# Transformer stack with four gated feed-forward layers and three mixing stages

A Trainium2 kernel in raw Bass, and a series of changes to it. Each change is traced through the code, then its result is given.

The kernel keeps x in SBUF as KC chunks and runs ffn(0), mixing stage A, ffn(1), stage B, ffn(2), stage C and ffn(3). sp streams weight tiles into a ring of four slots. act and dve split each tile into a high part and a low part, and pe multiplies in three products per pair into PSUM banks. pool loads modulation weights into the two halves of ada_raw and fetches memx, the matrices and the positions for stages A and B. Each engine runs its own instruction stream, and counting semaphores order them; several counts are given a starting value by dve's opening memsets, so the first trips pass their waits.

## The inputs

The reference program's inputs, by name, type and shape:

~~~text
x: float32 [1, 512, 1024]
mem: float32 [1, 256, 1024]
positions: int32 [1, 512]
g_ffn1: float32 [1, 1024]
w_ffn1_gate: float32 [1, 1024, 2816]
w_ffn1_up: float32 [1, 1024, 2816]
w_ffn1_down: float32 [1, 2816, 1024]
g_mix: float32 [1, 1024]
w_in: float32 [1, 1024, 1536]
g_q: float32 [1, 64]
g_k: float32 [1, 64]
sinks: float32 [1, 8]
w_dw: float32 [1, 31, 256]
b_dw: float32 [1, 256]
g_conv_ln: float32 [1, 256]
b_conv_ln: float32 [1, 256]
g_mem: float32 [1, 1024]
w_mem_kv: float32 [1, 1024, 512]
g_mq: float32 [1, 64]
g_mk: float32 [1, 64]
w_out: float32 [1, 1024, 1024]
g_ffn2: float32 [1, 1024]
w_ffn2_gate: float32 [1, 1024, 2816]
w_ffn2_up: float32 [1, 1024, 2816]
w_ffn2_down: float32 [1, 2816, 1024]
c_2: float32 [1, 1024]
positions_2: int32 [1, 512]
ada_w_2: float32 [2, 1024, 6144]
ada_b_2: float32 [2, 6144]
norm1_g_2: float32 [2, 1024]
norm2_g_2: float32 [2, 1024]
attn_w_in_2: float32 [1, 1024, 2120]
attn_q_norm_g_2: float32 [1, 64]
attn_k_norm_g_2: float32 [1, 64]
idx_k_ln_g_2: float32 [1, 64]
idx_k_ln_b_2: float32 [1, 64]
attn_w_out_2: float32 [1, 1024, 1024]
conv_w_in_2: float32 [1, 1024, 3072]
conv_w_2: float32 [1, 3, 1024]
conv_w_out_2: float32 [1, 1024, 1024]
ffn_w_gate_2: float32 [2, 1024, 2816]
ffn_w_up_2: float32 [2, 1024, 2816]
ffn_w_down_2: float32 [2, 2816, 1024]
~~~

## The kernel

This version passes the check below. Parts that the changes do not touch are left out, as marked.

~~~python
from contextlib import ExitStack
import math
import numpy as np
import concourse.bass as bass
from concourse import mybir
ALU = mybir.AluOpType
ACT = mybir.ActivationFunctionType
F32 = mybir.dt.float32
F32R = mybir.dt.float32r
I32 = mybir.dt.int32
AX_X = mybir.AxisListType.X
P = 128
T = 512
D = 1024
KC = D // P
FF = 2816
FC = FF // P
M = 256
TT = T // P
MT = M // P
HD = 64
RING = 4
LEAD = 2
WT = KC * P
DOWN_CUTS = (0, 6, 12, 17, 22)
UP_JOBS = 2 * FC
DOWN_JOBS = 4 * KC
ADA = 512
ADA_STEPS = 2 * 6 * D // ADA
ADA_PER_FFN = 8
CONV_A = 31
CONV_B = 3
PAD_A = CONV_A - 1
PAD_B = CONV_B - 1
TOPK = 128
ROUNDS = TOPK // 8
EPS = 1e-6
SCALE = HD ** -0.5
MASKED = -1e30
TAKEN = -3e38
NO_SINK = -3e38
WI_SCALE = 8 ** -0.5 * HD ** -0.5
TWO_PI = 2 * math.pi
PI_A = 6.28125
PI_B = float(np.float32(np.round((TWO_PI - PI_A) * 2 ** 21) / 2 ** 21))
PI_C = float(np.float32(TWO_PI - PI_A - PI_B))
ROUNDER = 1.5 * 2 ** 23
PI_CLAMP = 3.1415925
COLS = {}
# ... lines 50 to 56 left out
NCOLS = _at
MATS = {"ident": (0, P), "heads": (P, P), "pair_a": (2 * P, P), "pair_b": (3 * P, P), "mask": (4 * P, 2 * P)}
NMATS = 6 * P
class Marks:
    def __init__(self, sem, keys):
        self.sem, self.keys, self.given = sem, list(keys), 0
        self.value = {k: n + 1 for n, k in enumerate(self.keys)}
        assert len(self.value) == len(self.keys)
    def at(self, key):
        assert self.keys[self.given] == key, (key, self.keys[self.given])
        self.given += 1
        return self.sem
def build(nc, A, out):
    ctx = ExitStack()
    with ctx:
        def sem(name):
            return ctx.enter_context(nc.semaphore(name))
        def keep(name, cols, dt=F32):
            return ctx.enter_context(nc.sbuf_tensor(name, [P, cols], dt))
# ... lines 76 to 96 left out
        ps = ctx.enter_context(nc.psum_tensor("ps", [P, 8 * T], F32))
        def stage_memory(wanted):
            with ExitStack() as s:
                return [s.enter_context(nc.sbuf_tensor(n, [P, c], dt)) for n, c, dt in wanted]
# ... lines 101 to 119 left out
        def bank(n):
            return ps[:, n * T:(n + 1) * T]
        def chunk(t, k, width=T):
            return t[:, k * width:(k + 1) * width]
        def col(name, n=0, count=1):
            at = COLS[name][0] + n
            return cols[:, at:at + count]
        def f32(ap):
            return ap.bitcast(F32)
        UNITS_A = [("win", j, b, half) for j in range(4) for b in range(TT) for half in range(2)]
        UNITS_A += [("mem", j, b, half) for j in range(2) for b in range(TT) for half in range(2)]
        UNITS_B = [("dsa", j, b, half) for j in range(8) for b in range(TT) for half in range(2)]
        TILES_A = ["vA", "kA", "qA0", "qA1", "qA2", "qA3", "g0", "a0", "g1", "a1", "mq0", "mq1",
                   "mk0", "mk1", "mv0", "mv1"]
        TILES_B = ["ki", "wi", "qi0", "qi1", "qi2", "qi3", "vB0", "vB1", "kB0", "kB1"] + [f"qB{t}" for t in range(8)]
# ... lines 135 to 141 left out
        JOBS = at
        WEIGHTS = {"outA": "w_out", "outB": "w_out_b", "outC": "w_out_c", "mixA": "w_mix", "mixB": "w_mix_b",
# ... lines 144 to 176 left out
        def has_norm(t):
            return t[:2] in ("kA", "qA", "mq", "mk", "kB", "qB", "ki")
        def has_rope(t):
            return t[:2] in ("kA", "qA", "kB", "qB", "ki", "qi")
        def is_token_major(t):
            return t[:2] in ("vA", "mv", "vB", "wi")
        HEADS = [t for t in TILES_A + TILES_B if has_norm(t) or has_rope(t)]
        NORMS = [t for t in HEADS if has_norm(t)]
        ROPES = [t for t in HEADS if has_rope(t)]
        def in_step_order(tiles, late):
            keyed = []
            for t in tiles:
                lists = TILES_A if t in TILES_A else TILES_B
                keyed.append((lists is TILES_B, lists.index(t) + (late if t == "ki" else 0), t))
            return [t for _, _, t in sorted(keyed, key=lambda k: k[:2])]
# ... lines 192 to 201 left out
        UNITS = UNITS_A + UNITS_B
# ... lines 203 to 211 left out
        GROUPS = [("win", j) for j in range(4)] + [("mem", j) for j in range(2)] + [("dsa", j) for j in range(8)]
        g_hi = Marks(sem("g_hi"), ["c0", "c1"] + GROUPS)
        g_lo = Marks(sem("g_lo"), ["c0", "c1"] + GROUPS)
        IDX = [(b, h) for b in range(1, TT) for h in range(8)]
# ... lines 216 to 218 left out
        TOPS = []
# ... lines 220 to 222 left out
        TAB = ["ang", "turns", "whole", "r1", "r2", "r3", "clamp"]
# ... lines 224 to 234 left out
        def after(eng, marks, key):
            eng.wait_ge(marks.sem, marks.value[key])
        def after_nth(eng, marks, n):
            if n >= 0:
                eng.wait_ge(marks.sem, n + 1)
        block = ctx.enter_context(nc.Block())
        @block.sync
        def _(sp):
            def load(first, i, step, src):
                slot, width = first % RING, src.shape[-1]
                sp.wait_ge(w_lo_done, i * step + (first + 1))
                sp.dma_start(w_raw[:, slot * WT:slot * WT + width], src).then_inc(w_in[slot], 16)
            def tile_of(w, n):
                return A[w][bass.ds(n, 1), :, :].rearrange("a p n -> (a p) n")
            def ffn(n):
                J = first_job[f"ffn{n}"]
                with sp.Fori(0, FC // 2) as i:
                    for s in range(4):
                        load(J + s, i, 4, tile_of(f"{('gate', 'up')[s % 2]}{n}", i * 2 + s // 2))
                with sp.Fori(0, KC) as j:
                    for s in range(4):
                        load(J + UP_JOBS + s, j, 4,
                             A[f"down{n}"][bass.ds(j, 1), :, DOWN_CUTS[s] * P:DOWN_CUTS[s + 1] * P]
                             .rearrange("a p n -> (a p) n"))
            def project(stage, count):
                J = first_job[stage]
                with sp.Fori(0, count // 4) as i:
                    for s in range(4):
                        load(J + s, i, 4, tile_of(WEIGHTS[stage], i * 4 + s))
            sp.dma_start(cols[:, :], A["cols"]).then_inc(consts_in, 16)
            for k in range(KC):
                sp.dma_start(chunk(x, k), A["x"][k]).then_inc(x_in, 16)
            ffn(0)
            project("mixA", len(TILES_A))
            project("outA", KC)
            ffn(1)
            J = first_job["mixB"]
            for t, name in enumerate(TILES_B):
                width = KC * 8 if name == "wi" else WT
                load(J + t, 0, 4, A["w_mix_b"][t, :, 0:width])
            project("outB", KC)
            ffn(2)
            project("mixC", 3 * KC)
            project("outC", KC)
            ffn(3)
            for j in range(KC):
                sp.wait_ge(x_done, 8 * 7 + j + 1)
                sp.dma_start(out[j], chunk(x, j)).then_inc(out_done, 16)
            sp.wait_ge(out_done, 16 * KC)
        @block.gpsimd
        def _(pool):
            def ada_load(n, piece):
                pool.wait_ge(ada_sum_done, n * 8 + (2 * piece + 2))
                src = A["ada_w"][bass.ds(n, 1), :, piece * 2 * ADA:(piece + 1) * 2 * ADA]
                pool.dma_start(ada_raw[:, (piece % 2) * 2 * ADA:(piece % 2 + 1) * 2 * ADA],
                             src.rearrange("a p n -> (a p) n")).then_inc(ada_in[piece % 2], 16)
            def ada_steps(n):
                with pool.Fori(n * ADA_PER_FFN, (n + 1) * ADA_PER_FFN) as a:
                    for piece in range(4):
                        ada_load(a, piece)
            ada_steps(0)
            pool.wait_ge(x_done, 16)
            pool.dma_start(memx[:, :], A["mem"]).then_inc(stage_in, 16)
            pool.dma_start(matsA[:, :], A["mats"]).then_inc(stage_in, 16)
            pool.dma_start(ropA[:, 0:T].bitcast(I32), A["positions"]).then_inc(stage_in, 16)
            ada_steps(1)
            pool.wait_ge(x_done, 32)
            pool.dma_start(matsB[:, :], A["mats"]).then_inc(stage_in, 16)
            pool.dma_start(ropB[:, 0:T].bitcast(I32), A["positions_2"]).then_inc(stage_in, 16)
            ada_steps(2)
        @block.tensor
        def _(pe):
            def product(ready, dest, pairs, first, last):
                for n, ((s_hi, s_lo), (m_hi, m_lo)) in enumerate(pairs):
                    if ready:
                        ready(n)
                    pe.matmul(dest, s_hi, m_hi, start=first and n == 0, stop=False)
                    pe.matmul(dest, s_hi, m_lo, start=False, stop=False)
                    mm = pe.matmul(dest, s_lo, m_hi, start=False, stop=last and n == len(pairs) - 1)
                return mm
            def weights(first, k, width=P):
                at = (first % RING) * WT + k * width
                return w_hi[:, at:at + width], w_lo[:, at:at + width]
            def take(first, i=0, step=4):
                pe.wait_ge(w_lo_done, i * step + (first + 1 + RING))
            def moving(k, lo=0, width=T):
                return h_hi[:, k * T + lo:k * T + lo + width], h_lo[:, k * T + lo:k * T + lo + width]
            def norm_total(n):
                pe.wait_ge(ss_done, 9 * (n + 1))
                pe.matmul(bank(6), ones[:, :], ssum[:, :], start=True, stop=True).then_inc(total_done, 1)
            def ffn(n):
                norm_total({0: 0, 1: 2, 2: 4, 3: 6}[n])
                J = first_job[f"ffn{n}"]
                N = {0: 0, 1: 2, 2: 4, 3: 6}[n]
                def up(i, modulation):
                    for s in range(4):
                        if s % 2 == 0:
                            pe.wait_ge(hid_done, i * 2 + (n * FC + s // 2 + 1))
                        take(J + s, i)
                        ready = (lambda k: pe.wait_ge(h_lo_done, N * KC + k + 1)) if s == 0 else None
                        product(ready, bank(s), [(weights(J + s, k), moving(k)) for k in range(KC)], True, True)\
                            .then_inc(job_done, 1)
                    if modulation:
                        a = i + n * ADA_PER_FFN
                        pe.wait_ge(ada_sum_done, a * 8 + 12)
                        pe.wait_ge(ada_done, a + 1)
                        for q in range(ADA // P):
                            mm = pe.matmul(bank(7)[:, q:q + 1], ada_sum[:, q * P:(q + 1) * P], ones[:, 0:1],
                                           start=True, stop=True)
                        mm.then_inc(ada_mm_done, 1)
                def down(i):
                    for s in range(8):
                        tile, part = s // 4, s % 4
                        js = J + UP_JOBS + s
                        if part == 0:
                            pe.wait_ge(hid_lo_done, (n + 1) * FC + 2)
                            pe.wait_ge(x_done, i * 2 + (8 * (2 * n + 1) + tile - 1))
                        take(js, i, 8)
                        c0, c1 = DOWN_CUTS[part], DOWN_CUTS[part + 1]
                        product(None, bank(4 + tile),
                                [(weights(js, c - c0), (chunk(hid_hi, c), chunk(hid_lo, c))) for c in range(c0, c1)],
                                part == 0, part == 3).then_inc(job_done, 1)
                if n < 3:
                    with pe.Fori(0, ADA_PER_FFN) as i:
                        up(i, True)
                with pe.Fori(ADA_PER_FFN if n < 3 else 0, FC // 2) as i:
                    up(i, False)
                with pe.Fori(0, KC // 2) as i:
                    down(i)
            def project(stage, r, ready_sem, ready, hi=h_hi, lo=h_lo):
                J = first_job[stage]
                with pe.Fori(0, KC // 4) as i:
                    for s in range(4):
                        if s == 0:
                            pe.wait_ge(ready_sem, ready)
                        pe.wait_ge(x_done, i * 4 + (8 * r + s - 3))
                        take(J + s, i)
                        product(None, bank(s), [(weights(J + s, k), (chunk(hi, k), chunk(lo, k))) for k in range(KC)],
                                True, True)\
                            .then_inc(job_done, 1)
# ... lines 375 to 384 left out
            def tile_job(tiles, stage, m, n_norm):
                t, js = tiles[m], first_job[stage] + m
                freed(tiles, m)
                take(js)
                ready = (lambda k: pe.wait_ge(h_lo_done, n_norm * KC + k + 1)) if m == 0 else None
                dest = bank(m % 4)
                if t[:2] in ("mk", "mv"):
# ... lines 392 to 409 left out
            def head_sum(t, mats):
                after(pe, h_sq, t)
                n = h_sq.value[t] - 1
                after_nth(pe, h_std, n - 1)
                W = M if t[:2] == "mk" else T
                pe.matmul(bank(4)[:, 0:W], mats[:, P:2 * P], (hsA if mats is matsA else hsB)[:, (n % 2) * T:(n % 2) * T + W],
                          start=True, stop=True).then_inc(h_sum.at(t), 1)
            def head_turn(t, mats, which, qn):
                after(pe, h_normed, t)
                n = h_rot.value[t] - 1
                after_nth(pe, h_sin, n - 1)
                at = MATS[which][0]
                pe.matmul(bank(5), mats[:, at:at + P], chunk(qn, n % 2), start=True, stop=True)\
                    .then_inc(h_rot.at(t), 1)
            def attention(units, sc, tr, pv):
                for u in range(len(units) + 3):
                    if u < len(units):
                        sc(units[u])
                    if 2 <= u < len(units) + 2:
                        tr(units[u - 2])
                    if u >= 3:
                        pv(units[u - 3])
            def unit_score(unit, q, k, n):
                U = UNITS.index(unit)
                after_nth(pe, u_masked, U - 2)
                pe.matmul(bank(U % 2)[:, 0:n], q, k, start=True, stop=True).then_inc(u_score.at(unit), 1)
            def unit_turn(unit, p, width, mats, n):
                U = UNITS.index(unit)
                after(pe, u_prob, unit)
                after_nth(pe, u_pt, U - 2)
                for c in range(n // P):
                    mm = pe.transpose(bank(2 + U % 2)[:, c * P:(c + 1) * P],
                                      p[:, (U % 3) * width + c * P:(U % 3) * width + (c + 1) * P], mats[:, 0:P])
                mm.then_inc(u_turned.at(unit), 1)
            def unit_values(unit, pT, width, vs):
                kind, j, b, half = unit
                U = UNITS.index(unit)
                after(pe, u_pt, unit)
                G = GROUPS.index((kind, j))
# ... lines 449 to 457 left out
            norm_total(1)
            pe.wait_ge(stage_in, 48)
            for m in range(len(TILES_A) + 2):
                if m < len(TILES_A):
# ... lines 462 to 486 left out
            def turnA(unit):
                unit_turn(unit, pA, M + 8, matsA, P if unit[0] == "win" and unit[2] == 0 else 2 * P)
# ... lines 489 to 502 left out
            norm_total(3)
            pe.wait_ge(stage_in, 80)
            for m in range(len(TILES_B) + 2):
                if m < len(TILES_B):
# ... lines 507 to 519 left out
                if 8 <= m <= 10:
# ... lines 521 to 524 left out
                    for h in range(8):
                        I = IDX.index((b, h))
                        after_nth(pe, i_relu, I - 2)
                        rows = slice((h % 2) * HD, (h % 2 + 1) * HD)
                        pe.matmul(bank(6 + I % 2)[:, 0:n], qi[rows, (h // 2) * T + b * P:(h // 2) * T + (b + 1) * P],
                                  ki[rows, 0:n], start=True, stop=True).then_inc(i_score.at((b, h)), 1)
            def scoreB(unit):
                _, j, b, half = unit
                rows = slice(half * HD, (half + 1) * HD)
                n = (b + 1) * P
                unit_score(unit, qB[rows, j * T + b * P:j * T + (b + 1) * P],
                           kB[rows, (j // 4) * T:(j // 4) * T + n], n)
            def turnB(unit):
                unit_turn(unit, pB, T, matsB, (unit[2] + 1) * P)
            def valuesB(unit):
                _, j, b, half = unit
                at = (j // 4) * P + half * HD
                unit_values(unit, pTB, T, [vB[:, (j // 4) * TT * P + q * P + half * HD:
                                              (j // 4) * TT * P + q * P + (half + 1) * HD] for q in range(b + 1)])
# ... lines 544 to 548 left out
            J = first_job["mixC"]
            role_done = (c_done, z_done, y_done)
            with pe.Fori(0, 2) as i:
                for q in range(12):
                    pe.wait_ge(role_done[(q - 4) % 3], i * 4 + ((q - 4) // 3 + 3))
                    take(J + q, i, 12)
                    ready = (lambda k: pe.wait_ge(h_lo_done, 5 * KC + k + 1)) if q == 0 else None
                    product(ready, bank(q % 4), [(weights(J + q, k), moving(k)) for k in range(KC)], True, True)\
                        .then_inc(job_done, 1)
            project("outC", 6, y_lo_done, KC + 2, y_hi, y_lo)
            ffn(3)
        @block.scalar
        def _(act):
            def split(first, i, step):
                slot = first % RING
                act.wait_ge(w_in[slot], i * (16 * step // RING) + 16 * (first // RING + 1))
                act.wait_ge(job_done, i * step + (first + 1))
                act.activation(chunk(w_hi, slot, WT), chunk(w_raw, slot, WT), ACT.Copy).then_inc(w_hi_done, 1)
            def lead(first, i=0, step=4):
                if first + LEAD < JOBS or step > 4:
                    split(first + LEAD, i, step)
            def square_x(r, j, parity):
                act.wait_ge(x_done, j + (8 * r + 1))
                if not (r == 0 and isinstance(j, int) and j == 0):
                    act.wait_ge(ss_done, j + 9 * r)
                act.activation(chunk(tmp, parity), x[:, bass.ds(j * T, T)], ACT.Square).then_inc(sq_done, 1)
            def norm(n, shift):
                act.wait_ge(total_done, n + 1)
                act.activation(chunk(tmp, 2), bank(6), ACT.Sqrt, bias=tiny[:, 0:1], scale=1.0 / D)\
                    .then_inc(std_done, 1)
                for k in range(KC):
                    act.wait_ge(normed, KC * n + k + 1)
                    act.activation(chunk(h_hi, k), chunk(tmp, k % 3), ACT.Identity, bias=shift[:, k:k + 1])\
                        .then_inc(h_hi_done, 1)
            def ffn(n, shift):
                norm({0: 0, 1: 2, 2: 4, 3: 6}[n], shift)
                J = first_job[f"ffn{n}"]
                def up(i):
                    for s in range(4):
                        lead(J + s, i)
                        u = s // 2
                        F = n * FC + u
                        if s % 2 == 0:
                            act.wait_ge(job_done, i * 4 + (J + s + 1 + RING))
                            act.wait_ge(hid_done, i * 2 + (F + 1))
                            act.activation(chunk(tmp, u), bank(s), ACT.Silu).then_inc(silu_done, 1)
                        else:
                            act.wait_ge(hid_done, i * 2 + (F + 3))
                            act.activation(hid_hi[:, bass.ds(i * (2 * T) + u * T, T)], chunk(tmp, 2 + u), ACT.Copy)\
                                .then_inc(hid_hi_done, 1)
                def down(i, last):
                    for s in range(8):
                        if not (last and s >= 8 - LEAD):
                            split(J + UP_JOBS + s + LEAD, i, 8)
                        if s % 4 == 3 and n < 3:
                            square_x(2 * n + 1, i * 2 + s // 4, s // 4)
                with act.Fori(0, FC // 2) as i:
                    up(i)
                if n < 3:
                    with act.Fori(0, KC // 2) as i:
                        down(i, False)
                else:
                    with act.Fori(0, KC // 2 - 1) as i:
                        down(i, False)
                    down(KC // 2 - 1, True)
            def project(stage, r):
                J = first_job[stage]
                with act.Fori(0, KC // 4) as i:
                    for s in range(4):
                        lead(J + s, i)
                        square_x(r, i * 4 + s, s % 2)
            def tables(which, rop, sin, cos):
                after(act, d_misc, (which, "clamp"))
                act.activation(sin[:, :], rop[:, 0:T], ACT.Sin).then_inc(a_misc.at((which, "sin")), 1)
                act.activation(rop[:, T:2 * T], rop[:, 0:T], ACT.Abs).then_inc(a_misc.at((which, "abs")), 1)
                after(act, a_misc, (which, "abs"))
                act.activation(cos[:, :], rop[:, T:2 * T], ACT.Sin, bias=tiny[:, 1:2], scale=-1.0)\
                    .then_inc(a_misc.at((which, "cos")), 1)
            def head_square(t, js, hs, src=None):
# ... lines 628 to 630 left out
                W = M if t[:2] == "mk" else T
# ... lines 632 to 634 left out
            def head_std(t, hr):
# ... lines 636 to 639 left out
                W = M if t[:2] == "mk" else T
                act.activation(hr[:, 0:W], bank(4)[:, 0:W], ACT.Sqrt, bias=tiny[:, 0:1], scale=1.0 / HD)\
                    .then_inc(h_std.at(t), 1)
            def exp_unit(unit, sm, p, width, n):
                U = UNITS.index(unit)
# ... lines 645 to 650 left out
            def keep_turned(unit, pT, width, n):
                U = UNITS.index(unit)
                after(act, u_turned, unit)
                after_nth(act, u_out, U - 2)
                act.activation(pT[:, (U % 2) * width:(U % 2) * width + n], bank(2 + U % 2)[:, 0:n], ACT.Copy)\
                    .then_inc(u_pt.at(unit), 1)
            def group_high(kind, j, dest):
                G = GROUPS.index((kind, j))
                after(act, u_out, (kind, j, TT - 1, 1))
                act.activation(chunk(h_hi, dest), bank(4 + G % 2), ACT.Copy).then_inc(g_hi.at((kind, j)), 1)
            def attention(units, sm, p, width, pT, pT_width, size, dest):
                for u in range(len(units) + 4):
# ... lines 663 to 681 left out
            norm(1, none)
            act.wait_ge(stage_in, 48)
            tables("tabA", ropA, sinA, cosA)
            act.activation(qA[:, :], memx[:, :], ACT.Square).then_inc(a_misc.at("mem_sq"), 1)
            J = first_job["mixA"]
            for m in range(len(TILES_A) + 2):
                if m < len(TILES_A):
# ... lines 689 to 692 left out
                    elif t[:2] in ("vA", "mv"):
                        act.wait_ge(job_done, J + m + 1 + RING)
                        W = T if t == "vA" else M
# ... lines 696 to 708 left out
                if m == 7:
                    after(act, d_misc, ("mem", KC - 1))
                    act.activation(mh_hi[:, :], memx[:, :], ACT.Copy).then_inc(a_misc.at("mem_hi"), 1)
            for c in range(2):
                after(act, d_misc, f"ctr{c}")
# ... lines 714 to 722 left out
            for c in range(2):
                after(act, a_misc, f"conv_y{c}")
                act.activation(chunk(h_hi, 4 + c), chunk(conv, c), ACT.Copy).then_inc(g_hi.at(f"c{c}"), 1)
            attention(UNITS_A, smA, pA, M + 8, pTA, M,
                      lambda u: P if u[0] == "win" and u[2] == 0 else 2 * P,
# ... lines 728 to 730 left out
            norm(3, modc[:, 0:KC])
            act.wait_ge(stage_in, 80)
            tables("tabB", ropB, sinB, cosB)
            J = first_job["mixB"]
            for m in range(len(TILES_B) + 2):
# ... lines 736 to 757 left out
                if 8 <= m <= 10:
                    b = m - 7
                    n = (b + 1) * P
                    for h in range(8):
                        I = IDX.index((b, h))
# ... lines 763 to 770 left out
            J = first_job["mixC"]
            with act.Fori(0, 2) as i:
                for q in range(12):
# ... lines 774 to 779 left out
                    if role == 2:
                        act.wait_ge(y_done, i * 4 + (l + 3))
                        act.activation(y_hi[:, bass.ds(i * (4 * T) + l * T, T)], chunk(tap, l % 2), ACT.Copy).then_inc(y_hi_done, 1)
            project("outC", 6)
            ffn(3, modc[:, 9 * KC:10 * KC])
        @block.vector
        def _(dve):
            def split(first, i=0, step=4):
                slot = first % RING
                dve.wait_ge(w_hi_done, i * step + (first + 1))
                dve.tensor_tensor(chunk(w_lo, slot, WT), chunk(w_raw, slot, WT), f32(chunk(w_hi, slot, WT)),
                                  ALU.subtract).then_inc(w_lo_done, 1)
            def lead(first, i=0, step=4):
                if first + LEAD < JOBS or step > 4:
                    split(first + LEAD, i, step)
            def sum_x(r, j, parity):
                dve.wait_ge(sq_done, j + (8 * r + 1))
                dve.wait_ge(ss_done, j + (9 * r + 1))
                dve.tensor_tensor(ssum[:, :], ssum[:, :], chunk(tmp, parity), ALU.add).then_inc(ss_done, 1)
            def clear_sum(r):
                if r:
                    dve.wait_ge(total_done, r)
                dve.memset(ssum[:, :], 0.0).then_inc(ss_done, 1)
            def update_x(r, j, b, gates, job, i, step):
                dve.wait_ge(job_done, i * step + (job + 1 + RING))
                here = x[:, bass.ds(j * T, T)]
                dve.scalar_tensor_tensor(here, bank(b), gates[:, bass.ds(j, 1)], here, ALU.mult, ALU.add)\
                    .then_inc(x_done, 1)
            def norm(n, gain, shift):
                rstd = chunk(tmp, 3)
                dve.wait_ge(std_done, n + 1)
                dve.reciprocal(rstd, chunk(tmp, 2)).then_inc(rstd_done, 1)
                dve.wait_ge(rstd_done, n + 1)
                for k in range(KC + 1):
                    if k < KC:
                        if k > 2:
                            dve.wait_ge(h_lo_done, KC * n + k - 2)
                        dve.scalar_tensor_tensor(chunk(tmp, k % 3), chunk(x, k), gain[:, k:k + 1], rstd,
                                                 ALU.mult, ALU.mult).then_inc(normed, 1)
                    if k:
                        dve.wait_ge(h_hi_done, KC * n + k)
                        dve.scalar_tensor_tensor(chunk(h_lo, k - 1), chunk(tmp, (k - 1) % 3), shift[:, k - 1:k],
                                                 f32(chunk(h_hi, k - 1)), ALU.add, ALU.subtract)\
                            .then_inc(h_lo_done, 1)
            def ffn(n, gain, shift, gates):
                norm({0: 0, 1: 2, 2: 4, 3: 6}[n], gain, shift)
                J = first_job[f"ffn{n}"]
                def modulate(a, k):
                    piece = k // 2
                    w = ada_raw[:, (piece % 2) * 2 * ADA + (k % 2) * ADA:(piece % 2) * 2 * ADA + (k % 2 + 1) * ADA]
                    dve.wait_ge(ada_in[piece % 2], a * 32 + 16 * (piece // 2 + 1))
                    if k == 0:
                        dve.wait_ge(ada_mm_done, a + 1)
                        dve.tensor_scalar(ada_sum[:, :], w, c_act[:, 0:1], None, ALU.mult).then_inc(ada_sum_done, 1)
                    else:
                        dve.wait_ge(ada_sum_done, a * 8 + (k + 4))
                        dve.scalar_tensor_tensor(ada_sum[:, :], w, c_act[:, k:k + 1], ada_sum[:, :],
                                                 ALU.mult, ALU.add).then_inc(ada_sum_done, 1)
                def hidden_low(i, u):
                    dve.wait_ge(hid_hi_done, i * 2 + (n * FC + u + 1))
                    at = bass.ds(i * (2 * T) + u * T, T)
                    dve.tensor_tensor(hid_lo[:, at], chunk(tmp, 2 + u), f32(hid_hi[:, at]), ALU.subtract)\
                        .then_inc(hid_lo_done, 1)
                def up(i, modulation):
                    for s in range(4):
                        lead(J + s, i)
                        u = s // 2
                        if modulation:
                            for k in range(2 * s, 2 * s + 2):
                                modulate(i + n * ADA_PER_FFN, k)
                        if s % 2:
                            dve.wait_ge(job_done, i * 4 + (J + s + 1 + RING))
                            dve.wait_ge(silu_done, i * 2 + (n * FC + u + 1))
                            dve.wait_ge(hid_lo_done, i * 2 + (n * FC + u + 1))
                            dve.tensor_tensor(chunk(tmp, 2 + u), chunk(tmp, u), bank(s), ALU.mult)\
                                .then_inc(hid_done, 1)
                            hidden_low(i, u)
                    if modulation:
                        a = i + n * ADA_PER_FFN
                        dve.wait_ge(ada_mm_done, a + 2)
                        dve.tensor_tensor(modc[:, bass.ds(a * 4, 4)], bank(7)[:, 0:4],
                                          cols[:, bass.ds(a * 4 + COLS["ada_b"][0], 4)], ALU.add)\
                            .then_inc(ada_done, 1)
# ... lines 863 to 884 left out
            def project(stage, r, gates):
                J = first_job[stage]
                clear_sum(r)
                with dve.Fori(0, KC // 4) as i:
                    for s in range(4):
                        lead(J + s, i)
                        update_x(r, i * 4 + s, s, gates, J + s, i, 4)
                        sum_x(r, i * 4 + s, s % 2)
            def tables(which, rop, freq):
                one, two = chunk(rop, 0), chunk(rop, 1)
                def did(step):
                    return d_misc.at((which, step))
                def stands(step):
                    after(dve, d_misc, (which, step))
                dve.tensor_copy(two, one.bitcast(I32)).then_inc(did("pos"), 1)
                stands("pos")
                dve.tensor_scalar(one, two, freq, None, ALU.mult).then_inc(did("ang"), 1)
# ... lines 902 to 910 left out
            def head_norm(t, js, gain, hr, dest, src=None, bias=None):
                W = M if t[:2] == "mk" else T
                after(dve, h_std, t)
                dve.reciprocal(hr[:, 0:W], hr[:, 0:W]).then_inc(h_rstd.at(t), 1)
                after(dve, h_rstd, t)
                if has_rope(t):
                    after_nth(dve, h_sin, h_rot.value[t] - 3)
                if bias is None:
                    dve.scalar_tensor_tensor(dest, bank(js % 4)[:, 0:W], gain, hr[:, 0:W], ALU.mult, ALU.mult)\
                        .then_inc(h_normed.at(t), 1)
                else:
                    dve.scalar_tensor_tensor(dest, src, gain, hr[:, 0:W], ALU.mult, ALU.mult)\
                        .then_inc(d_misc.at("ki_g"), 1)
                    after(dve, d_misc, "ki_g")
                    dve.tensor_scalar(dest, dest, bias, None, ALU.add).then_inc(h_normed.at(t), 1)
            def head_rope(t, qn, rop, sin, cos, dest):
                n = h_rot.value[t] - 1
                after(dve, h_normed, t)
                after_nth(dve, h_roped, n - 1)
                dve.tensor_tensor(chunk(rop, 0), chunk(qn, n % 2), cos[:, :], ALU.mult)
                after(dve, h_rot, t)
                dve.tensor_tensor(chunk(rop, 1), bank(5), sin[:, :], ALU.mult).then_inc(h_sin.at(t), 1)
                after(dve, h_sin, t)
                dve.tensor_tensor(dest, chunk(rop, 0), chunk(rop, 1), ALU.add).then_inc(h_roped.at(t), 1)
            def turned_of(t, qn):
                return chunk(qn, (h_rot.value[t] - 1) % 2)
            def mask_unit(unit, sm, width, mask, n, sink):
                U = UNITS.index(unit)
# ... lines 939 to 952 left out
            def weigh_unit(unit, p, width, n):
                U = UNITS.index(unit)
# ... lines 955 to 960 left out
            def group_low(kind, j, dest):
                G = GROUPS.index((kind, j))
                after(dve, g_hi, (kind, j))
                dve.tensor_tensor(chunk(h_lo, dest), bank(4 + G % 2), f32(chunk(h_hi, dest)), ALU.subtract)\
                    .then_inc(g_lo.at((kind, j)), 1)
# ... lines 966 to 971 left out
                    if u >= 5 and units[u - 5][2:] == (TT - 1, 1):
                        kind, j = units[u - 5][:2]
                        group_low(kind, j, dest(kind, j))
            dve.memset(ones[:, :], 1.0).then_inc(job_done, RING)
            dve.memset(tiny[:, 0:1], EPS).then_inc(w_lo_done, RING)
            dve.memset(tiny[:, 1:2], math.pi / 2).then_inc(hid_done, 2)
            dve.memset(top8[:, 5:6], 0.0).then_inc(hid_lo_done, 2)
            dve.memset(top8[:, 6:7], 0.0).then_inc(tap_done, 4)
            dve.memset(top8[:, 7:8], 0.0).then_inc(y_lo_done, 2)
            dve.memset(flat[:, 0:KC], 0.0).then_inc(ada_sum_done, 4)
            dve.memset(flat[:, KC:2 * KC], 0.5).then_inc(ada_mm_done, 1)
            dve.memset(flat[:, 2 * KC:3 * KC], 1.0).then_inc(ada_done, 1)
            dve.memset(top8[:, 0:1], 0.0).then_inc(x_done, KC)
            dve.memset(top8[:, 1:2], 0.0).then_inc(c_done, 2)
            dve.memset(top8[:, 2:3], 0.0).then_inc(z_done, 2)
            dve.memset(top8[:, 3:4], 0.0).then_inc(y_done, 2)
            none, half, whole = (flat[:, n * KC:(n + 1) * KC] for n in range(3))
            clear_sum(0)
# ... lines 990 to 995 left out
            norm(1, col("g_mix", 0, KC), none)
            dve.wait_ge(stage_in, 48)
            tables("tabA", ropA, col("freq_a"))
            dve.memset(glu[:, 0:PAD_A], 0.0)
# ... lines 1000 to 1002 left out
            J = first_job["mixA"]
            GAINS = {"kA": "g_k", "qA": "g_q", "mq": "g_mq", "mk": "g_mk"}
# ... lines 1005 to 1015 left out
            for m in range(len(TILES_A) + 2):
# ... lines 1017 to 1037 left out
                if m == 6:
# ... lines 1039 to 1041 left out
                    for k in range(KC):
                        dve.scalar_tensor_tensor(chunk(memx, k, M), chunk(memx, k, M), col("g_mem", k), ssum[:, M:2 * M],
                                                 ALU.mult, ALU.mult).then_inc(d_misc.at(("mem", k)), 1)
                if m == 8:
                    after(dve, a_misc, "mem_hi")
# ... lines 1047 to 1081 left out
            def gains(n, g, scale_at, need):
                dve.wait_ge(ada_done, need + 1)
                dve.scalar_tensor_tensor(geff[:, n * KC:(n + 1) * KC], modc[:, scale_at * KC:(scale_at + 1) * KC], 1.0,
                                         col(g, 0, KC), ALU.add, ALU.mult).then_inc(d_misc.at(f"geff{n}"), 1)
# ... lines 1086 to 1088 left out
            norm(3, geff[:, 0:KC], modc[:, 0:KC])
            dve.wait_ge(stage_in, 80)
            tables("tabB", ropB, col("freq_b"))
            after(dve, a_misc, ("tabB", "cos"))
            J = first_job["mixB"]
            starts = {1: 0, 2: 2 * P, 3: 5 * P}
            def index_sum(b, h):
                n = (b + 1) * P
                I = IDX.index((b, h))
# ... lines 1098 to 1106 left out
            def take_top(b, rounds):
                n = (b + 1) * P
                s = score[:, starts[b]:starts[b] + n]
                for r in rounds:
# ... lines 1111 to 1115 left out
                    after(dve, top, (b, "tri") if r == 0 else (b, r - 1, "take"))
                    dve.max(top8[:, :], s).then_inc(top.at((b, r, "max")), 1)
                    after(dve, top, (b, r, "max"))
                    dve.match_replace(s, top8[:, :], s, TAKEN).then_inc(top.at((b, r, "take")), 1)
                    if r == ROUNDS - 1:
                        after(dve, top, (b, r, "take"))
                        dve.tensor_scalar(dmask[:, starts[b]:starts[b] + n], s, TAKEN / 2, MASKED, ALU.is_gt, ALU.mult)\
                            .then_inc(top.at((b, "mask")), 1)
            for m in range(len(TILES_B) + 2):
# ... lines 1125 to 1132 left out
                if 2 <= m <= len(TILES_B):
                    t = TILES_B[m - 1]
                    if has_norm(t):
                        head_norm(t, J + m - 1, col("g_k2" if t[0] == "k" else "g_q2"), hrB, turned_of(t, qnB))
                    elif has_rope(t):
                        dve.wait_ge(job_done, J + m + RING)
                        after_nth(dve, h_sin, h_rot.value[t] - 3)
                        dve.tensor_copy(turned_of(t, qnB), bank((J + m - 1) % 4)).then_inc(h_normed.at(t), 1)
                if m == 3:
                    head_rope("ki", qnB, ropB, sinB, cosB, ki[:, :])
                if m >= 3 and has_rope(TILES_B[m - 2]):
                    t = TILES_B[m - 2]
                    whole_of = {"kB": kB, "qB": qB, "qi": qi}[t[:2]]
# ... lines 1146 to 1174 left out
            J = first_job["mixC"]
            with dve.Fori(0, 2) as i:
                for q in range(12):
                    lead(J + q, i, 12)
                    l, role = q // 3, q % 3
                    z0 = (l % 2) * (PAD_B + T)
                    y = chunk(tap, l % 2)
                    if role == 1:
                        dve.wait_ge(c_done, i * 4 + (l + 3))
                        dve.wait_ge(job_done, i * 12 + (J + q + 1 + RING))
                        dve.wait_ge(tap_done, i * 12 + (3 * l + 1))
                        dve.tensor_tensor(zc[:, z0 + PAD_B:z0 + PAD_B + T], chunk(c_sb, l % 2), bank(q % 4), ALU.mult)\
                            .then_inc(z_done, 1)
                        dve.wait_ge(z_done, i * 4 + (l + 3))
                        for t in range(CONV_B):
                            w = cols[:, bass.ds(i * (4 * CONV_B) + (COLS["conv_w"][0] + l * CONV_B + t), 1)]
                            z = zc[:, z0 + t:z0 + t + T]
                            if t == 0:
                                dve.wait_ge(y_lo_done, i * 4 + (l + 1))
                                dve.tensor_scalar(y, z, w, None, ALU.mult).then_inc(tap_done, 1)
                            else:
                                dve.wait_ge(tap_done, i * 12 + (3 * l + t + 4))
                                dve.scalar_tensor_tensor(y, z, w, y, ALU.mult, ALU.add).then_inc(tap_done, 1)
                    if role == 2:
                        dve.wait_ge(job_done, i * 12 + (J + q + 1 + RING))
                        dve.wait_ge(tap_done, i * 12 + (3 * l + 7))
                        dve.tensor_tensor(y, y, bank(q % 4), ALU.mult).then_inc(y_done, 1)
                        dve.wait_ge(y_hi_done, i * 4 + (l + 1))
                        at = bass.ds(i * (4 * T) + l * T, T)
                        dve.tensor_tensor(y_lo[:, at], y, f32(y_hi[:, at]), ALU.subtract).then_inc(y_lo_done, 1)
            project("outC", 6, modc[:, 8 * KC:9 * KC])
            ffn(3, geff[:, 3 * KC:4 * KC], modc[:, 9 * KC:10 * KC], modc[:, 11 * KC:12 * KC])
def matrices():
# ... lines 1208 to 1223 left out
def columns(v):
    v = np.asarray(v).reshape(-1, P)
    return v.T
def tiles(w, cols=P):
    w = np.asarray(w)
    return np.ascontiguousarray(w.reshape(w.shape[0] // P, P, -1, cols).transpose(2, 1, 0, 3)).reshape(
        w.shape[1] // cols, P, -1)
def heads_apart(w, axis, order):
    w = np.moveaxis(np.asarray(w), axis, 0)
    w = w.reshape((-1, HD) + w.shape[1:])[order]
    return np.moveaxis(w.reshape((-1,) + w.shape[2:]), 0, axis)
# ... lines 1235 to 1285 left out
def kernel(**inputs):
# ... lines 1287 to 1290 left out
    aps = {n: nc.dram_tensor(f"in_{n}", a.shape, mybir.dt.from_np(a.dtype), kind="ExternalInput").ap()
           for n, a in arrays.items()}
    out = nc.dram_tensor("out", (KC, P, T), F32, kind="ExternalOutput").ap()
# ... lines 1294 to 1298 left out
~~~

## The check

Each version is built for the chip and then run in the instruction-level simulator with its race detector on. The run must end, and the outputs must be finite and agree with the reference within bounds. A version can fail by a data race (a PSUM bank conflict among them), a semaphore race, a deadlock, NaN or inf, wrong values, a read of memory that it has not written, or a refusal by the build. The simulator fills memory that was never written with NaN and refuses most reads of bytes that still belong to an earlier tile.

## Change 1, to the kernel above

~~~diff
--- before.py
+++ after.py
@@ -812,13 +812,11 @@
                 dve.wait_ge(rstd_done, n + 1)
                 for k in range(KC + 1):
                     if k < KC:
-                        if k > 2:
-                            dve.wait_ge(h_lo_done, KC * n + k - 2)
-                        dve.scalar_tensor_tensor(chunk(tmp, k % 3), chunk(x, k), gain[:, k:k + 1], rstd,
+                        dve.scalar_tensor_tensor(chunk(tmp, k % 2), chunk(x, k), gain[:, k:k + 1], rstd,
                                                  ALU.mult, ALU.mult).then_inc(normed, 1)
                     if k:
                         dve.wait_ge(h_hi_done, KC * n + k)
-                        dve.scalar_tensor_tensor(chunk(h_lo, k - 1), chunk(tmp, (k - 1) % 3), shift[:, k - 1:k],
+                        dve.scalar_tensor_tensor(chunk(h_lo, k - 1), chunk(tmp, (k - 1) % 2), shift[:, k - 1:k],
                                                  f32(chunk(h_hi, k - 1)), ALU.add, ALU.subtract)\
                             .then_inc(h_lo_done, 1)
             def ffn(n, gain, shift, gates):
~~~

The change makes dve's norm cycle through two chunks of tmp and drops its h_lo_done wait. Two things are to be checked: whether act's norm reads, for every k, the chunk of tmp that dve's norm wrote for that k, and whether both readers of a chunk of tmp are finished before dve's norm writes it again without the h_lo_done wait.

dve's norm now puts k = 0, 1, 2, 3 into chunks 0, 1, 0, 1 of `tmp`. act's norm still reads `chunk(tmp, k % 3)`, so chunks 0, 1, 2, 0. At k = 2 act reads chunk 2, which holds its own Sqrt result, and not the product dve wrote for k = 2. These values would be wrong on a chip too. But act's k = 2 waits for `normed` 3, which dve's k = 2 write raises, so that write is met first.

Chunk 0 has two readers after k = 0. act's read is covered, because dve waits for `h_hi_done` 1 in its k = 1 pass. Next dve issues the `h_lo` operation for chunk 0, which reads `tmp` chunk 0 and raises `h_lo_done` to 1. The next instruction is the k = 2 write into chunk 0, with no wait in between.

The Trainium skill, "VectorE: DVE Perf Modes", says that a next operation which is not held starts early, so adjacency is no completion signal. dve's write of `tmp` races with its own read.

Verdict: it fails with a data race.

Result: the version failed with a data race.

~~~text
RaceCondition: Single-core race (core 0)
WRITE(tmp) without proper synchronization with prior op READ(tmp) which is DVE instruction #28, but this WRITE is only synchronized with DVE instructions through #26.
Prior Instruction I-7960 : DVE TensorScalarPtr wait:S[h_hi_done]>=1 out=[dt.float32r@h_lo_set:[[4096, 128], [1, 512]]] in=[dt.float32@tmp_set:[[2048, 128], [1, 512]], dt.float32@flat_set:[[24, 128], [1, 1]], dt.float32@h_hi_set:[[4096, 128], [1, 512]]] op0=AluOpType.add reverse0=False op1=AluOpType.subtract reverse1=False apply_transpose=False is_tensor_scalar_addr=False is_scalar_tensor_tensor=True is_tensor_tensor_scan=False negate_second_output=False  update:S[h_lo_done]++1
[cut]
~~~

## Change 2, to the kernel above

~~~diff
--- before.py
+++ after.py
@@ -1190,14 +1190,13 @@
                             w = cols[:, bass.ds(i * (4 * CONV_B) + (COLS["conv_w"][0] + l * CONV_B + t), 1)]
                             z = zc[:, z0 + t:z0 + t + T]
                             if t == 0:
-                                dve.wait_ge(y_lo_done, i * 4 + (l + 1))
                                 dve.tensor_scalar(y, z, w, None, ALU.mult).then_inc(tap_done, 1)
                             else:
-                                dve.wait_ge(tap_done, i * 12 + (3 * l + t + 4))
+                                dve.wait_ge(tap_done, i * 12 + (3 * l + t))
                                 dve.scalar_tensor_tensor(y, z, w, y, ALU.mult, ALU.add).then_inc(tap_done, 1)
                     if role == 2:
                         dve.wait_ge(job_done, i * 12 + (J + q + 1 + RING))
-                        dve.wait_ge(tap_done, i * 12 + (3 * l + 7))
+                        dve.wait_ge(tap_done, i * 12 + (3 * l + 3))
                         dve.tensor_tensor(y, y, bank(q % 4), ALU.mult).then_inc(y_done, 1)
                         dve.wait_ge(y_hi_done, i * 4 + (l + 1))
                         at = bass.ds(i * (4 * T) + l * T, T)
~~~

The change lowers the tap_done thresholds inside the mixC taps and final product by four and drops the y_lo_done wait before the first tap. Two things are to be checked: whether each tap_done threshold, given the count tap_done starts from, is reached only after the preceding write of y, and whether all earlier readers of y's chunk of tap are finished when the first tap overwrites it.

`dve.memset(top8[:, 6:7], 0.0).then_inc(tap_done, 4)` starts `tap_done` at 4, and each block adds three. Before block l of trip i the count is 12i + 3l + 4. The new thresholds are 12i + 3l + 1 and + 2 for the second and third taps, and + 3 for the product in role 2. All lie below the count that stands before the block's first tap.

In block 0 of the first trip, tap 0 writes `y` in `tap` chunk 0 and would bring the count to 5. Tap 1 asks for 1, passes on the initial 4, and reads `y` directly behind that write. The Trainium skill, "VectorE: DVE Perf Modes", states that the drain makes no same-engine read-after-write safe, with stale tails measured. This read of `tap` is a race.

The dropped `y_lo_done` wait does no harm. Ahead of block l's taps dve waits for `z_done` i * 4 + l + 3, the block's own product. That product follows block l - 2's subtraction on VectorE's strict FIFO queue, and the subtraction itself followed act's `y_hi` copy.

Verdict: it fails with a data race.

Result: the version failed with a data race.

~~~text
RaceCondition: Single-core race (core 0)
READ(tap) without proper synchronization with prior op WRITE(tap) which is DVE instruction #1786, but this READ is only synchronized with DVE instructions through #1785.
Prior Instruction I-11098 : DVE TensorScalarPtr out=[dt.float32@tap_set:[[1024, 128], [1, 512]]] in=[dt.float32@zc_set:[[1028, 128], [1, 512]], dt.float32@cols_set:R[DVE_tmp_11103][[278, 128], [1, 1]]] op0=AluOpType.mult reverse0=False op1=AluOpType.bypass reverse1=False apply_transpose=False is_tensor_scalar_addr=False is_scalar_tensor_tensor=False is_tensor_tensor_scan=False negate_second_output=False  update:S[tap_done]++1
[cut]
~~~

## Change 3, to the kernel above

~~~diff
--- before.py
+++ after.py
@@ -244,13 +244,25 @@
                 slot, width = first % RING, src.shape[-1]
                 sp.wait_ge(w_lo_done, i * step + (first + 1))
                 sp.dma_start(w_raw[:, slot * WT:slot * WT + width], src).then_inc(w_in[slot], 16)
+            def ada_load(n, piece):
+                sp.wait_ge(ada_sum_done, n * 8 + (2 * piece + 2))
+                src = A["ada_w"][bass.ds(n, 1), :, piece * 2 * ADA:(piece + 1) * 2 * ADA]
+                sp.dma_start(ada_raw[:, (piece % 2) * 2 * ADA:(piece % 2 + 1) * 2 * ADA],
+                             src.rearrange("a p n -> (a p) n")).then_inc(ada_in[piece % 2], 16)
             def tile_of(w, n):
                 return A[w][bass.ds(n, 1), :, :].rearrange("a p n -> (a p) n")
             def ffn(n):
                 J = first_job[f"ffn{n}"]
-                with sp.Fori(0, FC // 2) as i:
+                def up(i, modulation):
                     for s in range(4):
                         load(J + s, i, 4, tile_of(f"{('gate', 'up')[s % 2]}{n}", i * 2 + s // 2))
+                        if modulation:
+                            ada_load(i + n * ADA_PER_FFN, s)
+                if n < 3:
+                    with sp.Fori(0, ADA_PER_FFN) as i:
+                        up(i, True)
+                with sp.Fori(ADA_PER_FFN if n < 3 else 0, FC // 2) as i:
+                    up(i, False)
                 with sp.Fori(0, KC) as j:
                     for s in range(4):
                         load(J + UP_JOBS + s, j, 4,
@@ -283,25 +295,13 @@
             sp.wait_ge(out_done, 16 * KC)
         @block.gpsimd
         def _(pool):
-            def ada_load(n, piece):
-                pool.wait_ge(ada_sum_done, n * 8 + (2 * piece + 2))
-                src = A["ada_w"][bass.ds(n, 1), :, piece * 2 * ADA:(piece + 1) * 2 * ADA]
-                pool.dma_start(ada_raw[:, (piece % 2) * 2 * ADA:(piece % 2 + 1) * 2 * ADA],
-                             src.rearrange("a p n -> (a p) n")).then_inc(ada_in[piece % 2], 16)
-            def ada_steps(n):
-                with pool.Fori(n * ADA_PER_FFN, (n + 1) * ADA_PER_FFN) as a:
-                    for piece in range(4):
-                        ada_load(a, piece)
-            ada_steps(0)
             pool.wait_ge(x_done, 16)
             pool.dma_start(memx[:, :], A["mem"]).then_inc(stage_in, 16)
             pool.dma_start(matsA[:, :], A["mats"]).then_inc(stage_in, 16)
             pool.dma_start(ropA[:, 0:T].bitcast(I32), A["positions"]).then_inc(stage_in, 16)
-            ada_steps(1)
             pool.wait_ge(x_done, 32)
             pool.dma_start(matsB[:, :], A["mats"]).then_inc(stage_in, 16)
             pool.dma_start(ropB[:, 0:T].bitcast(I32), A["positions_2"]).then_inc(stage_in, 16)
-            ada_steps(2)
         @block.tensor
         def _(pe):
             def product(ready, dest, pairs, first, last):
~~~

The change moves the ada_w loads from pool to sp, interleaved with the up weight loads, leaving pool only the stage loads. Two things are to be checked: whether sp's ada_sum_done waits never hold back a weight load that dve needs before it can raise ada_sum_done, and whether x_done alone keeps pool's loads of memx, matsA, ropA, matsB and ropB off memory still in use.

At step s of trip a, sp issues the weight load for s, then waits for `ada_sum_done` 8a + 2s + 2. The count starts at 4 and dve adds two per step, so 8a + 2s + 6 stands after step s, and sp is waiting for step s - 2. On trip 0, pieces 0 and 1 pass on the initial 4. Step s - 2 begins with `lead`, which splits the weight LEAD = 2 jobs further on: job s, just issued. Its piece, s - 2, was issued two loads earlier. The next weight, s + 1, is first split at step s - 1. An odd step's wait for its own product, and the trip-end matmul that stands behind the trip's fourth product on pe, need no later weight. No circle forms.

`x_done` starts at 8 and `update_x` adds one per chunk, so 16 means ffn(0)'s eight updates and 32 adds outA's and ffn(1)'s. `update_x` waits for `job_done` of its product, and matmuls complete in order. The deleted pool steps required `ada_sum_done` 64 and 128; dve reaches 68 and 132 in the up trips, ahead of those down updates. The `x_done` waits therefore contain everything the deleted ones proved.

Verdict: it passes the check.

Result: the version passed the check.

## Change 4, to the kernel above

~~~diff
--- before.py
+++ after.py
@@ -1136,7 +1136,7 @@
                         head_norm(t, J + m - 1, col("g_k2" if t[0] == "k" else "g_q2"), hrB, turned_of(t, qnB))
                     elif has_rope(t):
                         dve.wait_ge(job_done, J + m + RING)
-                        after_nth(dve, h_sin, h_rot.value[t] - 3)
+                        after_nth(dve, h_rot, h_rot.value[t] - 3)
                         dve.tensor_copy(turned_of(t, qnB), bank((J + m - 1) % 4)).then_inc(h_normed.at(t), 1)
                 if m == 3:
                     head_rope("ki", qnB, ropB, sinB, cosB, ki[:, :])
@@ -1182,7 +1182,6 @@
                     if role == 1:
                         dve.wait_ge(c_done, i * 4 + (l + 3))
                         dve.wait_ge(job_done, i * 12 + (J + q + 1 + RING))
-                        dve.wait_ge(tap_done, i * 12 + (3 * l + 1))
                         dve.tensor_tensor(zc[:, z0 + PAD_B:z0 + PAD_B + T], chunk(c_sb, l % 2), bank(q % 4), ALU.mult)\
                             .then_inc(z_done, 1)
                         dve.wait_ge(z_done, i * 4 + (l + 3))
~~~

The change makes the copy into qnB wait on h_rot instead of h_sin, and drops the tap_done wait before zc is written. Two things are to be checked: whether both head_turn and head_rope have finished reading a chunk of qnB when tensor_copy rewrites it, and whether the taps that read a half of zc are finished when the next product is written there.

`turned_of` picks chunk `(h_rot.value[t] - 1) % 2`, so a chunk of qnB last served the tile two places earlier. `after_nth(dve, h_rot, h_rot.value[t] - 3)` waits for value - 2, the increment of that tile's `head_turn` matmul, so pe's read is over. dve's own read is the first product in `head_rope`. dve then issues the second product, which raises `h_sin`, and waits in `after(dve, h_sin, t)`. VectorE's queue is strict FIFO (the Trainium skill, "PSUM — Partial Sum Buffer"), so that wait covers the first product. The copies serve qi0 to qi3 at m = 3 to 6. For qi1, ki was roped at m = 3; for qi2 and qi3, qi0 and qi1 were roped at m = 4 and 5. qi0 follows only ki, which has the other chunk. Both readers are finished.

`tap_done` starts at 4 and block l's third tap brings it to 12i + 3l + 7. Role 2 of that block waits for exactly this number. The same half of `zc` is next written by role 1 two blocks later, across trips too. All three taps have finished by then.

Verdict: it passes the check.

Result: the version passed the check.

## Change 5, on top of change 3

~~~diff
--- before.py
+++ after.py
@@ -277,9 +277,16 @@
             for k in range(KC):
                 sp.dma_start(chunk(x, k), A["x"][k]).then_inc(x_in, 16)
             ffn(0)
+            sp.wait_ge(x_done, 16)
+            sp.dma_start(matsA[:, :], A["mats"]).then_inc(stage_in, 16)
+            sp.dma_start(ropA[:, 0:T].bitcast(I32), A["positions"]).then_inc(stage_in, 16)
+            sp.dma_start(memx[:, :], A["mem"]).then_inc(stage_in, 16)
             project("mixA", len(TILES_A))
             project("outA", KC)
             ffn(1)
+            sp.wait_ge(x_done, 32)
+            sp.dma_start(matsB[:, :], A["mats"]).then_inc(stage_in, 16)
+            sp.dma_start(ropB[:, 0:T].bitcast(I32), A["positions_2"]).then_inc(stage_in, 16)
             J = first_job["mixB"]
             for t, name in enumerate(TILES_B):
                 width = KC * 8 if name == "wi" else WT
@@ -578,7 +585,7 @@
                     .then_inc(std_done, 1)
                 for k in range(KC):
                     act.wait_ge(normed, KC * n + k + 1)
-                    act.activation(chunk(h_hi, k), chunk(tmp, k % 3), ACT.Identity, bias=shift[:, k:k + 1])\
+                    act.activation(chunk(h_hi, k), chunk(tmp, k % 2), ACT.Identity, bias=shift[:, k:k + 1])\
                         .then_inc(h_hi_done, 1)
             def ffn(n, shift):
                 norm({0: 0, 1: 2, 2: 4, 3: 6}[n], shift)
@@ -812,13 +819,11 @@
                 dve.wait_ge(rstd_done, n + 1)
                 for k in range(KC + 1):
                     if k < KC:
-                        if k > 2:
-                            dve.wait_ge(h_lo_done, KC * n + k - 2)
-                        dve.scalar_tensor_tensor(chunk(tmp, k % 3), chunk(x, k), gain[:, k:k + 1], rstd,
+                        dve.scalar_tensor_tensor(chunk(tmp, k % 2), chunk(x, k), gain[:, k:k + 1], rstd,
                                                  ALU.mult, ALU.mult).then_inc(normed, 1)
                     if k:
                         dve.wait_ge(h_hi_done, KC * n + k)
-                        dve.scalar_tensor_tensor(chunk(h_lo, k - 1), chunk(tmp, (k - 1) % 3), shift[:, k - 1:k],
+                        dve.scalar_tensor_tensor(chunk(h_lo, k - 1), chunk(tmp, (k - 1) % 2), shift[:, k - 1:k],
                                                  f32(chunk(h_hi, k - 1)), ALU.add, ALU.subtract)\
                             .then_inc(h_lo_done, 1)
             def ffn(n, gain, shift, gates):
@@ -850,7 +855,6 @@
                         if s % 2:
                             dve.wait_ge(job_done, i * 4 + (J + s + 1 + RING))
                             dve.wait_ge(silu_done, i * 2 + (n * FC + u + 1))
-                            dve.wait_ge(hid_lo_done, i * 2 + (n * FC + u + 1))
                             dve.tensor_tensor(chunk(tmp, 2 + u), chunk(tmp, u), bank(s), ALU.mult)\
                                 .then_inc(hid_done, 1)
                             hidden_low(i, u)
@@ -914,7 +918,7 @@
                 dve.reciprocal(hr[:, 0:W], hr[:, 0:W]).then_inc(h_rstd.at(t), 1)
                 after(dve, h_rstd, t)
                 if has_rope(t):
-                    after_nth(dve, h_sin, h_rot.value[t] - 3)
+                    after_nth(dve, h_rot, h_rot.value[t] - 3)
                 if bias is None:
                     dve.scalar_tensor_tensor(dest, bank(js % 4)[:, 0:W], gain, hr[:, 0:W], ALU.mult, ALU.mult)\
                         .then_inc(h_normed.at(t), 1)
@@ -926,7 +930,6 @@
             def head_rope(t, qn, rop, sin, cos, dest):
                 n = h_rot.value[t] - 1
                 after(dve, h_normed, t)
-                after_nth(dve, h_roped, n - 1)
                 dve.tensor_tensor(chunk(rop, 0), chunk(qn, n % 2), cos[:, :], ALU.mult)
                 after(dve, h_rot, t)
                 dve.tensor_tensor(chunk(rop, 1), bank(5), sin[:, :], ALU.mult).then_inc(h_sin.at(t), 1)
@@ -975,9 +978,6 @@
             dve.memset(ones[:, :], 1.0).then_inc(job_done, RING)
             dve.memset(tiny[:, 0:1], EPS).then_inc(w_lo_done, RING)
             dve.memset(tiny[:, 1:2], math.pi / 2).then_inc(hid_done, 2)
-            dve.memset(top8[:, 5:6], 0.0).then_inc(hid_lo_done, 2)
-            dve.memset(top8[:, 6:7], 0.0).then_inc(tap_done, 4)
-            dve.memset(top8[:, 7:8], 0.0).then_inc(y_lo_done, 2)
             dve.memset(flat[:, 0:KC], 0.0).then_inc(ada_sum_done, 4)
             dve.memset(flat[:, KC:2 * KC], 0.5).then_inc(ada_mm_done, 1)
             dve.memset(flat[:, 2 * KC:3 * KC], 1.0).then_inc(ada_done, 1)
@@ -1136,7 +1136,7 @@
                         head_norm(t, J + m - 1, col("g_k2" if t[0] == "k" else "g_q2"), hrB, turned_of(t, qnB))
                     elif has_rope(t):
                         dve.wait_ge(job_done, J + m + RING)
-                        after_nth(dve, h_sin, h_rot.value[t] - 3)
+                        after_nth(dve, h_rot, h_rot.value[t] - 3)
                         dve.tensor_copy(turned_of(t, qnB), bank((J + m - 1) % 4)).then_inc(h_normed.at(t), 1)
                 if m == 3:
                     head_rope("ki", qnB, ropB, sinB, cosB, ki[:, :])
@@ -1182,7 +1182,6 @@
                     if role == 1:
                         dve.wait_ge(c_done, i * 4 + (l + 3))
                         dve.wait_ge(job_done, i * 12 + (J + q + 1 + RING))
-                        dve.wait_ge(tap_done, i * 12 + (3 * l + 1))
                         dve.tensor_tensor(zc[:, z0 + PAD_B:z0 + PAD_B + T], chunk(c_sb, l % 2), bank(q % 4), ALU.mult)\
                             .then_inc(z_done, 1)
                         dve.wait_ge(z_done, i * 4 + (l + 3))
@@ -1190,14 +1189,13 @@
                             w = cols[:, bass.ds(i * (4 * CONV_B) + (COLS["conv_w"][0] + l * CONV_B + t), 1)]
                             z = zc[:, z0 + t:z0 + t + T]
                             if t == 0:
-                                dve.wait_ge(y_lo_done, i * 4 + (l + 1))
                                 dve.tensor_scalar(y, z, w, None, ALU.mult).then_inc(tap_done, 1)
                             else:
-                                dve.wait_ge(tap_done, i * 12 + (3 * l + t + 4))
+                                dve.wait_ge(tap_done, i * 12 + (3 * l + t))
                                 dve.scalar_tensor_tensor(y, z, w, y, ALU.mult, ALU.add).then_inc(tap_done, 1)
                     if role == 2:
                         dve.wait_ge(job_done, i * 12 + (J + q + 1 + RING))
-                        dve.wait_ge(tap_done, i * 12 + (3 * l + 7))
+                        dve.wait_ge(tap_done, i * 12 + (3 * l + 3))
                         dve.tensor_tensor(y, y, bank(q % 4), ALU.mult).then_inc(y_done, 1)
                         dve.wait_ge(y_hi_done, i * 4 + (l + 1))
                         at = bass.ds(i * (4 * T) + l * T, T)
~~~

The change adds the stage loads on sp between weight loads while pool keeps its own, uses two tmp chunks in norm, and removes or loosens several dve waits and three initial semaphore counts. Two things are to be checked: whether every remaining hid_lo_done and y_lo_done threshold can be reached, and whether sp's x_done waits can be met without the mixA and mixB weights that sp loads after them.

`hidden_low` adds one per hidden tile, 22 in ffn(0), and the diff deletes the starting 2. `pe.wait_ge(hid_lo_done, (n + 1) * FC + 2)` still asks for 24 ahead of ffn(0)'s first down product. `y_lo_done` likewise gets eight increments, while outC asks for KC + 2 = 10. Neither can be met.

sp's first new wait is `x_done` 16, the initial 8 plus ffn(0)'s eight updates. Each update waits for down products that pe never starts, so that wait could never be met, and mixA's weights would stay unissued. That deadlock is one fault of the diff, but norm(0) runs before any down product of ffn(0).

In norm(0), act and dve both use `k % 2`. dve writes k = 0 to chunk 0 and k = 1 to chunk 1, waits for `h_hi_done` 1, reads chunk 0 for `h_lo`, then writes k = 2 to chunk 0. The wait covers act's read. dve's own read raises `h_lo_done` to 1, and dve does not wait for it before its very next instruction overwrites `tmp` chunk 0. That write races with the read.

Verdict: it fails with a data race.

Result: the version failed with a data race.

~~~text
RaceCondition: Single-core race (core 0)
WRITE(tmp) without proper synchronization with prior op READ(tmp) which is DVE instruction #25, but this WRITE is only synchronized with DVE instructions through #23.
Prior Instruction I-8058 : DVE TensorScalarPtr wait:S[h_hi_done]>=1 out=[dt.float32r@h_lo_set:[[4096, 128], [1, 512]]] in=[dt.float32@tmp_set:[[2048, 128], [1, 512]], dt.float32@flat_set:[[24, 128], [1, 1]], dt.float32@h_hi_set:[[4096, 128], [1, 512]]] op0=AluOpType.add reverse0=False op1=AluOpType.subtract reverse1=False apply_transpose=False is_tensor_scalar_addr=False is_scalar_tensor_tensor=True is_tensor_tensor_scan=False negate_second_output=False  update:S[h_lo_done]++1
[cut]
~~~
